# A change to a kernel

A Trainium2 kernel in Tile. Each change is traced through the code before it is run; then its result is given, and at the end why.

## The inputs

From the reference program:

~~~python
D_MODEL = 1024
BATCH = 1
SEQ = 256
DEPTH = 1
CHUNK = 64
SG_BLOCK = 128
A_WIDTH = 1024
A_GROUPS = 8
A_GROUP_DIM = A_WIDTH // A_GROUPS
B_WIDTH = 1024
B_GROUPS = 8
CONV_WIDTH = 3
D_FF = 4 * D_MODEL
N_BRANCHES = 2
EPS = 1e-6
IN_COLS = 2 * A_WIDTH + 3 * B_WIDTH + N_BRANCHES * D_MODEL
D_MIX = D_MODEL
D_MLSTM = D_MIX // 2
D_MOBA = D_MIX - D_MLSTM
MLSTM_HEADS = 4
MLSTM_HEAD_DIM = D_MLSTM // MLSTM_HEADS
MLSTM_CHUNK = 64
CONV_WIDTH_2 = 4
MOBA_HEADS = 8
MOBA_HEAD_DIM = D_MOBA // MOBA_HEADS
MOBA_BLOCK = 256
MOBA_TOPK = 3
MOBA_Q_CHUNK = 32
N_GROUPS = 4
EXPERTS_PER_GROUP = 8
N_EXPERTS = N_GROUPS * EXPERTS_PER_GROUP
EXPERT_TOPK = 2
D_EXPERT = 512
MOE_ROW_BLOCK = 256
IN_COLS_2 = 4 * D_MLSTM + 2 * MLSTM_HEADS + 3 * D_MOBA
_drawn_inputs = setup_inputs
def setup_inputs(seed=0):
    out = dict(first_inputs(seed))
    for name, value in second_inputs(seed + 1).items():
        if name != "x":
            out[name + "_2"] = value
    return out
def setup_inputs(seed=0):
    import zlib
    import numpy as np
    out = dict(_drawn_inputs(seed))
    spreads = {}
    factors = {'b_gate': 8.0,
     'b_ada_2': 2.906,
     'g_norm1_2': 8.0,
     'b_conv_2': 8.0,
     'g_mlstm_head_2': 8.0,
     'g_norm2_2': 5.031,
     'b_router_group_2': 8.0,
     'b_router_expert_2': 8.0,
     'g_final_2': 2.86}
    for name, (base, spread) in spreads.items():
        noise = np.random.default_rng([zlib.crc32(name.encode()), seed]).standard_normal(out[name].shape)
        drawn = base * np.exp(spread * noise) if base else spread * noise
        out[name] = __import__('jax').numpy.asarray(drawn.astype(out[name].dtype))
    for name, factor in factors.items():
        out[name] = (out[name] * factor).astype(out[name].dtype)
    return out
~~~

## The kernel

This version passes the check below. Parts that the changes do not touch are left out, as marked.

~~~python
from contextlib import ExitStack
import concourse.bass as bass
import concourse.tile as tile
from concourse import mybir
from concourse._compat import with_exitstack
F32 = mybir.dt.float32
F32R = mybir.dt.float32r
I32 = mybir.dt.int32
U32 = mybir.dt.uint32
AF = mybir.ActivationFunctionType
OP = mybir.AluOpType
AX = mybir.AxisListType
PSUM = bass.MemoryType.PSUM
EPS = 1e-6
D = 1024
T = 256
NE = 32
NP = NE // 2
CAP = 64
NR = 40
NB = 4
PL = 1
PRM = {}
# ... lines 24 to 28 left out
NPRM = _off
CST = {}
_off = 0
for _n, _w in (("ident", 128), ("ones", 1), ("tri", 128), ("iota", 64),
               ("iota32", 32), ("grp32", 32), ("sel", 32), ("amask", 128)):
    CST[_n] = (_off, _w)
    _off += _w
NCST = _off
class Half:
    def __init__(self, src, users, pieces):
        self.src, self.users, self.pieces = src, users, pieces
        self.tile = self.mate = None
    @property
    def v(self):
        return self.tile.rearrange("p (k c) -> p k c", k=4)
class Group:
    def __init__(self, slot, mode, act, k0, banks, first, last, evac):
        self.slot, self.nk, self.mode, self.act = slot, 4 * len(slot), mode, act
        self.k0, self.banks, self.first, self.last, self.evac = k0, banks, first, last, evac
# ... lines 48 to 50 left out
def tile_fused(ctx: ExitStack, tc: tile.TileContext, I, out, dbg=None):
# ... lines 52 to 54 left out
    cp = ctx.enter_context(tc.tile_pool(name="const", bufs=1))
    ap_ = ctx.enter_context(tc.tile_pool(name="acts", bufs=1))
    wp = ctx.enter_context(tc.tile_pool(name="wring", bufs=1))
    cv = ctx.enter_context(tc.tile_pool(name="conv", bufs=1))
    tp = ctx.enter_context(tc.tile_pool(name="tmp", bufs=4))
    sm = ctx.enter_context(tc.tile_pool(name="small", bufs=2))
    pp = ctx.enter_context(tc.tile_pool(name="psum", bufs=1, space=PSUM))
    ctx.enter_context(tc.manual_schedule())
    def dump(name, t):
        if name in dbg:
            sp.dma_start(dbg[name], t)
    def bank(i):
        return pp.tile([128, 512], F32, tag=f"P{i}", name=f"P{i}")
    def big(tag, shape, dt=F32):
        return ap_.tile(list(shape), dt, tag=tag, name=tag)
    def tmp(shape=(128, 2, 256), dt=F32):
        return tp.tile(list(shape), dt, tag="t", name="t")
    def small(shape, dt=F32, name="s", bufs=2):
        return sm.tile(list(shape), dt, tag=name, name=name, bufs=bufs)
    def v2(ps):
        return ps.rearrange("p (j t) -> p j t", j=2)
    cst = cp.tile([128, NCST], F32, name="cst")
    prm = cp.tile([128, NPRM], F32, name="prm")
    xT = big("X", (128, 8, 256))
    area_c = big("C", (128, 8 * 259))
    wlo_all = [cv.tile([128, 2, 2, 512], F32R, tag=f"WL{i}", name="wlo") for i in range(2)]
    rw = cp.tile([128, 8, NR], F32, name="rw")
    brow = cp.tile([128, NR], F32, name="brow")
    misc = cp.tile([128, 4], F32, name="misc")
# ... lines 84 to 87 left out
    sc_ = cp.tile([128, 8], F32, name="sc")
    mod = cp.tile([128, 48], F32, name="mod")
    G1 = cp.tile([128, 8], F32, name="G1")
    G2 = cp.tile([128, 8], F32, name="G2")
    gq = cp.tile([128, 8, 2], F32, name="gq")
    def C(n):
        o, w = CST[n]
        return cst[:, o:o + w]
    ident, tri, iota = C("ident"), C("tri"), C("iota")
    ones = C("ones").to_broadcast([128, 128])
    def V(n, i):
        return prm[:, PRM[n] + i:PRM[n] + i + 1]
    def pv(n):
        return prm[:, PRM[n]:PRM[n] + 8]
    def modv(i):
        return mod[:, 8 * i:8 * i + 8]
    loads = []
    state = {"next": 0}
    free = []
    def issue(tag, pl=wp):
        if state["next"] >= len(loads):
            free.append((tag, pl))
            return
        s = loads[state["next"]]
        state["next"] += 1
        fill(s, tag, pl)
    def fill(s, tag, pl, also=()):
        s.tile = pl.tile([128, 2048], F32, tag=tag, name=tag)
# ... lines 116 to 128 left out
    def use(s):
        s.users -= 1
        if s.users == 0:
            issue(s.tag, s.pool)
    def add_slot(src, users, pieces=1):
        s = [Half(src[i], users, pieces) for i in range(2)]
        loads.extend(s)
        return s
    steps = []
    convd = {}
    late = []
    def fn(f, *a):
        steps.append(("f", lambda: f(*a)))
    def group(g, hooks=None):
        hooks = hooks or {}
        for kp in range(g.nk // 2):
            steps.append(("u", g, kp))
            for f in hooks.get(kp, ()):
                steps.append(("f", f))
    def conv(j, units):
# ... lines 149 to 156 left out
        hi = cv.tile([128, 2, 512], F32R, tag="whi", name="whi", bufs=NB)
# ... lines 158 to 200 left out
    def split(*parts):
        for hi, lo, src in parts:
            act.activation(hi, src, AF.Copy)
        for hi, lo, src in parts:
            dve.tensor_tensor(lo, src, hi.bitcast(F32), op=OP.subtract)
    def half_of(name, m, t):
        return A[name][0][:, m:m + 2, :], A[name][1][:, m:m + 2, :], t
    def newton(y, v, w, iters):
        a = small([128, w], name=f"nwa{w}")
        b = small([128, w], name=f"nwb{w}")
        for _ in range(iters):
            dve.tensor_tensor(a, y, y, op=OP.mult)
            dve.scalar_tensor_tensor(b, a, -0.5, v, op0=OP.mult, op1=OP.mult)
            dve.scalar_tensor_tensor(y, b, 1.5, y, op0=OP.add, op1=OP.mult)
    def rsqrt(v, w, use_act=False):
        y = small([128, w], name=f"rs{w}", bufs=3)
        if use_act:
            q = small([128, w], name=f"rsq{w}")
            act.activation(q, v, AF.Sqrt)
            dve.reciprocal(y, q)
            newton(y, v, w, 1)
# ... lines 222 to 227 left out
    def diag(r):
        dg = tmp((128, 2, 128))
        for n in range(2):
            dve.tensor_scalar(dg[:, n, :], ident, r[:, n:n + 1], None, op0=OP.mult)
        return dg
    def bcast_tok(r, b, dg=None):
        dg = dg or diag(r)
        ps = bank(b)
        pe.matmul(ps[:, 0:256], ones, dg.rearrange("p n t -> p (n t)"), start=True, stop=True)
        return ps[:, 0:256]
    def keep(ps):
        act.activation(rb1, ps, AF.Copy)
        return rb1
    def tok_mm(ps, sq, k, rhs, first, last):
        for n in range(2):
            pe.matmul(ps[:, n * 128:(n + 1) * 128], sq[:, n * 128:(n + 1) * 128], rhs,
                      start=first and n == 0, stop=last, skip_group_check=True)
    def mean_eps(ps, scale, eps, name):
        v = small([128, 2], name=name)
        dve.tensor_scalar(v, ps[:, 0:256:128], scale, eps, op0=OP.mult, op1=OP.add)
        return v
    def mac(e, y, z, w):
        if e is pool:
            pool.tensor_scalar(pmac, z, w, None, op0=OP.mult)
            pool.tensor_tensor(y, y, pmac, op=OP.add)
        else:
            dve.scalar_tensor_tensor(y, z, w, y, op0=OP.mult, op1=OP.add)
    A = {}
    st = {}
    def pair(tag, name):
        A[name] = tuple(big(f"{tag}{i}", (128, 8, 256), F32R) for i in range(2))
    def h_of(n):
        return lambda: A[n]
    MM = [0, 1, 2]
    mmi = [0]
    def mmb(n=2):
        r = []
        for _ in range(n):
            r.append(MM[mmi[0] % len(MM)])
            mmi[0] += 1
        return r
# ... lines 269 to 271 left out
        def op(k):
            w = s[k // 4].v[:, k % 4, :]
            if k == 0:
                dve.tensor_scalar(adac, w, sc_[:, 0:1], None, op0=OP.mult)
            else:
                dve.scalar_tensor_tensor(adac, w, sc_[:, k:k + 1], adac, op0=OP.mult, op1=OP.add)
            if k % 4 == 3:
                use(s[k // 4])
        def turn():
            sl["ar"] = small([128, 4, 4], name="ar", bufs=1)
            t = tmp((128, 16, 32))
            dve.transpose(t.rearrange("p b c -> p (b c)"), adac)
            dve.tensor_reduce(sl["ar"].rearrange("p f q -> p (f q)"), t, AX.X, OP.add)
        def fin():
            ps = bank(3)
            for q in range(4):
                pe.matmul(ps[32 * q:32 * q + 32, 0:4], C("sel"), sl["ar"][:, :, q], start=True, stop=True,
                          skip_group_check=True, tile_position=(0, 32 * q))
            ba = PRM["bada"]
            dve.tensor_tensor(mod[:, 4 * i:4 * i + 4], ps[:, 0:4], prm[:, ba + 4 * i:ba + 4 * i + 4], op=OP.add)
        return [(s[k // 4], lambda k=k: op(k)) for k in range(8)] + [(s[1], turn, 1), (s[1], lambda: None, 1), (s[1], fin)]
    def ada_pe(i, r):
        if (i, r) == (4, 0):
            st["adaps"] = bank(3)
        ps = st["adaps"]
        s = sl["ada", i][r]
        for q in range(4):
            k = 4 * r + q
            pe.matmul(ps[32 * q:32 * q + 32, :], cwin[:, k, 31 - i:63 - i], s.v[:, q, :], start=(i, r) == (4, 0),
                      stop=(i, r) == (5, 1), skip_group_check=True, tile_position=(0, 32 * q))
        use(s)
    def ada_pe_out1():
        st["adasb"] = tmp((128, 512))
        act.activation(st["adasb"], st["adaps"], AF.Copy)
    def ada_pe_out2(b):
        po = bank(b)
        for f in range(4):
            pe.matmul(po[:, f * 32:(f + 1) * 32], st["adasb"][:, f * 128:(f + 1) * 128], C("sel"),
                      start=f == 0, stop=True, skip_group_check=True)
        ba = PRM["bada"]
        o = po[:, 0:128].rearrange("p (f i) -> p i f", f=4)[:, 4:6, :]
        dve.tensor_tensor(mod[:, 16:24].rearrange("p (i f) -> p i f", f=4), o,
                          prm[:, ba + 16:ba + 24].rearrange("p (i f) -> p i f", f=4), op=OP.add)
# ... lines 315 to 333 left out
    def ev_xs(ch):
        def f(ps):
            if ch == 0:
                st["zx"] = area_c[:, 0:8 * 258].rearrange("p (k t) -> p k t", k=8)
                pool.memset(st["zx"][:, :, 0:2], 0.0)
            for j in range(2):
                m = 4 * ch + 2 * j
                dve.tensor_tensor(st["zx"][:, m:m + 2, 2:258], v2(ps[j]),
                                  st["rxb"][:, None, :].to_broadcast([128, 2, 256]), op=OP.mult)
        return f
# ... lines 344 to 359 left out
    def ev_u(ch):
        def f(ps):
            if ch == 0:
                pair("E", "a")
            ts = [tmp() for j in range(2)]
            for j, t in enumerate(ts):
                act.activation(t, v2(ps[j]), AF.Gelu)
            for j, t in enumerate(ts):
                m = 4 * ch + 2 * j
                dve.tensor_tensor(t, t, st["mx"][:, m:m + 2, :], op=OP.mult)
            split(*(half_of("a", 4 * ch + 2 * j, t) for j, t in enumerate(ts)))
        return f
# ... lines 372 to 386 left out
    def ev_sig(ch, tag, name, off):
        def f(ps):
            if ch == 0:
                st[name] = big(tag, (128, 8, 256))
            for m4 in range(4):
                m = 4 * ch + m4
                act.activation(st[name][:, m, :], ps[m4 // 2][:, (m4 % 2) * 256:(m4 % 2 + 1) * 256], AF.Sigmoid,
                               bias=V("bgate", off + m))
        return f
    def ev_bg(ch):
        def f(ps):
            if ch == 0:
                pair("F", "c")
            ts = [tmp() for j in range(2)]
            for j, t in enumerate(ts):
                m = 4 * ch + 2 * j
                dve.tensor_tensor(t, v2(ps[j]), st["y"][:, m:m + 2, :], op=OP.mult)
            split(*(half_of("c", 4 * ch + 2 * j, t) for j, t in enumerate(ts)))
        return f
    def ev_pa(ch):
        def f(ps):
            for j in range(2):
                m = 4 * ch + 2 * j
                s = st["sga"][:, m:m + 2, :]
                dve.tensor_tensor(s, v2(ps[j]), s, op=OP.mult)
        return f
    def ev_pb(ch):
        def f(ps):
            if ch == 0:
                pair("H", "m")
            ts = [tmp() for j in range(2)]
            for j, t in enumerate(ts):
                m = 4 * ch + 2 * j
                dve.tensor_tensor(t, v2(ps[j]), st["sgb"][:, m:m + 2, :], op=OP.mult)
                dve.tensor_tensor(t, t, st["sga"][:, m:m + 2, :], op=OP.add)
            split(*(half_of("m", 4 * ch + 2 * j, t) for j, t in enumerate(ts)))
        return f
    def ev_wo(ch):
        def f(ps):
            if ch == 0:
                pair("E", "xg")
            for j in range(2):
                m = 4 * ch + 2 * j
                x1 = xT[:, m:m + 2, :]
                dve.tensor_tensor(x1, v2(ps[j]), x1, op=OP.add)
                for i in (m, m + 1):
                    act.activation(A["xg"][0][:, i, :], xT[:, i, :], AF.Copy, scale=V("gff", i))
            for i in range(4 * ch, 4 * ch + 4):
                dve.scalar_tensor_tensor(A["xg"][1][:, i, :], xT[:, i, :], V("gff", i),
                                         A["xg"][0][:, i, :].bitcast(F32), op0=OP.mult, op1=OP.subtract)
            for j in range(2):
                m = 4 * ch + 2 * j
                x1 = xT[:, m:m + 2, :]
                if m == 0:
                    st["sqs"] = big("B", (128, 2, 256))
# ... lines 442 to 447 left out
    def ff_norm1():
        ps = bank(4)
        for j in range(2):
            tok_mm(ps, st["sqs"][:, j, :], j, ones, j == 0, j == 1)
        st["rff"] = rsqrt(mean_eps(ps, 1.0 / D, EPS, "msff"), 2, True)
    def ff_norm2():
        st["rffb"] = keep(bcast_tok(st["rff"], 5, st["dg"]))
    def ev_f1(c):
        def f(ps):
            if c == 0:
                st["z"] = [big(f"H{i}", (128, 2, 4, 256), F32R) for i in range(2)]
            t4 = st["z"][c % 2]
            A["z", c] = (t4[:, 0], t4[:, 1])
            ts = [tmp() for j in range(2)]
            for j, t in enumerate(ts):
                dve.scalar_tensor_tensor(t, v2(ps[j]), 0.0, st["rffb"][:, None, :].to_broadcast([128, 2, 256]),
                                         op0=OP.max, op1=OP.mult)
            for t in ts:
                act.activation(t, t, AF.Square)
            split(*(half_of(("z", c), 2 * j, t) for j, t in enumerate(ts)))
        return f
    def ev_f2(ps):
        st["sq2"] = big("E0", (128, 8, 256))
        for j in range(2):
            x2 = xT[:, 2 * j:2 * j + 2, :]
            dve.tensor_tensor(x2, v2(ps[j]), x2, op=OP.add)
            act.activation(st["sq2"][:, 2 * j:2 * j + 2, :], x2, AF.Square)
    def ev_f2m(m, ps):
        x2 = xT[:, 4 + m, :]
        dve.tensor_tensor(x2, ps, x2, op=OP.add)
        act.activation(st["sq2"][:, 4 + m, :], x2, AF.Square)
        for k in {0: (), 2: (0, 1, 2, 4), 1: (3, 6), 3: (5,)}[m]:
            bn_sum(k)
    def g1_prep():
        pool.memset(gq, 1.0)
        dve.tensor_tensor(gq[:, :, 0], pv("gfin"), pv("gfin"), op=OP.mult)
        dve.tensor_scalar(gq[:, :, 0], gq[:, :, 0], EPS, None, op0=OP.add)
        dve.scalar_tensor_tensor(G1, modv(1), 1.0, pv("g1"), op0=OP.add, op1=OP.mult)
        dve.tensor_tensor(G1, G1, pv("gfin"), op=OP.mult)
    def bn_sum(m):
        if m == 0:
            st["psR"] = bank(4)
        for n in range(2):
            pe.matmul(st["psR"][:, n * 128:(n + 1) * 128], st["sq2"][:, m, n * 128:(n + 1) * 128],
                      gq[:, m, None, :].to_broadcast([128, 64, 2]), start=m == 0 and n == 0, stop=m == 7,
                      skip_group_check=True)
    def bn_r(i):
        v = small([128, 2], name="msR")
        dve.tensor_scalar(v, st["psR"][:, i:256:128], 1.0 / D, (EPS * EPS, EPS)[i], op0=OP.mult, op1=OP.add)
        st["R", i] = rsqrt(v, 2, True)
    def bn_hn():
        rb = bcast_tok(st["R", 0], 5)
        pair("F", "hn")
        ts = {}
        for k in range(9):
            if k < 8:
                ts[k] = tmp((128, 256))
                dve.scalar_tensor_tensor(ts[k], xT[:, k, :], G1[:, k:k + 1], rb, op0=OP.mult, op1=OP.mult)
                act.activation(A["hn"][0][:, k, :], ts[k], AF.Identity, bias=modv(0)[:, k:k + 1])
            if k:
                hi, lo = (x[:, k - 1, :] for x in A["hn"])
                dve.scalar_tensor_tensor(lo, ts.pop(k - 1), modv(0)[:, k - 1:k], hi.bitcast(F32),
                                         op0=OP.add, op1=OP.subtract)
            if k in (2, 4):
                conv(late[0], units)
                late.pop(0)
    def bn_xb1():
        st["r1b"] = keep(bcast_tok(st["R", 1], 4, st["dg"]))
    def bn_xb2(k0):
        for k in range(k0, k0 + 4):
            dve.scalar_tensor_tensor(xT[:, k, :], xT[:, k, :], V("gfin", k), st["r1b"], op0=OP.mult, op1=OP.mult)
    def conv_gates(j):
        hi = cv.tile([128, 8, 128], F32R, tag="whi", name="whi", bufs=NB)
        lo = wlo_all[(j + shift) % NB // 2][:, (j + shift) % 2].rearrange("p a (b c) -> p (a b) c", c=128)
        pool.memset(hi.bitcast(F32), 0.0)
        pool.memset(lo.bitcast(F32), 0.0)
        g = gw.rearrange("p (k a c) -> p k a c", k=8, a=2)
        h4 = hi[:, :, 0:64].rearrange("p k (a c) -> p k a c", a=2)[:, :, :, 0:4]
        l4 = lo[:, :, 0:64].rearrange("p k (a c) -> p k a c", a=2)[:, :, :, 0:4]
        act.activation(h4, g, AF.Copy)
        dve.tensor_tensor(l4, g, h4.bitcast(F32), op=OP.subtract)
        return hi, lo
    def mm_gates(w):
        whi, wlo = w
        hhi, hlo = A["hn"]
        ps = bank(7)
        for k in range(8):
            for i, (w_, a_) in enumerate(((whi, hhi), (whi, hlo), (wlo, hhi))):
                pe.matmul(ps[:, 0:256], w_[:, k, :], a_[:, k, :], start=k == 0 and i == 0,
                          stop=k == 7 and i == 2, skip_group_check=True)
        gt = tmp()
        st["gt"] = gt
        act.activation(gt[0:4, 0, :], ps[0:4, 0:256], AF.Identity, bias=misc[0:4, 1:2])
        act.activation(gt[0:4, 1, :], ps[32:36, 0:256], AF.Identity, bias=misc[0:4, 2:3])
    def gate_chain():
        gi, gf = st["gt"][0:4, 0, :], st["gt"][0:4, 1, :]
        e = tmp()
        ab, mn = e[0:4, 0, :], e[0:4, 1, :]
        act.activation(ab, gf, AF.Abs)
        act.activation(ab, ab, AF.Exp, scale=-1.0)
        act.activation(ab, ab, AF.Ln, bias=1.0)
        dve.tensor_scalar(mn, gf, 0.0, None, op0=OP.min)
        dve.tensor_tensor(mn, mn, ab, op=OP.subtract)
        o = tmp()
        on, cf = o[0:4, 0, :], o[0:4, 1, :]
        dve.memset(on, 1.0)
        dve.tensor_tensor_scan(cf, on, mn, 0.0, op0=OP.mult, op1=OP.add)
        r = tmp()
        a_, b_ = r[0:4, 0, :], r[0:4, 1, :]
        dve.tensor_tensor(a_, gi, cf, op=OP.subtract)
        dve.tensor_tensor_scan(b_, on, a_, 0.0, op0=OP.mult, op1=OP.max)
        nm = mn
        dve.scalar_tensor_tensor(nm, cf, -1.0, b_, op0=OP.mult, op1=OP.subtract)
        st["rows"] = (a_, b_, nm)
    def gate_tr():
        a_, b_, nm = st["rows"]
        ps = bank(3)
        for i, r in ((0, a_), (1, nm)):
            for n in range(2):
                c = 8 * i + 4 * n
                pe.transpose(ps[:, c:c + 4], r[:, n * 128:(n + 1) * 128], ident[0:4, 0:4])
        aT = small([128, 8], name="aT")
        act.activation(aT, ps[:, 0:8], AF.Copy)
        st["aT"], st["enp"] = aT, ps
    def gate_w():
        b_, aT = st["rows"][1], st["aT"]
        st["sc"] = big("E0", (128, 4, 384))
        for hh in range(2):
            pb = bank(5 + hh)
            for j in range(2):
                h = 2 * hh + j
                pe.matmul(pb[:, j * 256:(j + 1) * 256], ident[0:4, h:h + 1].to_broadcast([4, 128]), b_,
                          start=j == 0, stop=True, skip_group_check=True)
            for j in range(2):
                h = 2 * hh + j
                w = st["sc"][:, h, :]
                dve.tensor_scalar(w[:, 0:256], pb[:, j * 256:(j + 1) * 256], aT[:, h:h + 1], 0.0,
                                  op0=OP.subtract, op1=OP.max)
                dve.tensor_scalar(w[:, 256:384], pb[:, j * 256 + 128:(j + 1) * 256], aT[:, 4 + h:5 + h], 0.0,
                                  op0=OP.subtract, op1=OP.max)
    def gate_exp():
        st["en"] = small([128, 8], name="en")
        act.activation(st["en"], st["enp"][:, 8:16], AF.Exp)
        for h in range(4):
            w = st["sc"][:, h, :]
            act.activation(w, w, AF.Exp, scale=-1.0)
            wv = w.rearrange("p (b t) -> p b t", b=3)[:, 0::2, :]
            pool.affine_select(wv, wv, pattern=[[0, 2], [1, 128]], compare_op=OP.is_ge, fill=0.0,
                               base=0, channel_multiplier=-1)
    def ev_qk(ch):
        def f(ps):
            if ch == 0:
                st["zq"] = area_c[:, 0:8 * 259].rearrange("p (k t) -> p k t", k=8)
                pool.memset(st["zq"][:, :, 0:3], 0.0)
                st["qk"] = big("B", (128, 8, 256))
            zq = st["zq"]
            for j in range(2):
                m = 4 * ch + 2 * j
                act.activation(zq[:, m:m + 2, 3:259], v2(ps[j]), AF.Copy)
            for m in range(4 * ch, 4 * ch + 4):
                e = pool if m % 4 == 3 else dve
                y = st["qk"][:, m, :]
                e.tensor_scalar(y, zq[:, m, 3:259], V("wconv", 24 + m), V("bconv", m), op0=OP.mult, op1=OP.add)
                for k in (2, 1, 0):
                    mac(e, y, zq[:, m, k:k + 256], V("wconv", 8 * k + m))
        return f
    def qk_silu(ch):
        for j in range(2):
            y = st["qk"][:, 4 * ch + 2 * j:4 * ch + 2 * j + 2, :]
            act.activation(y, y, AF.Silu)
    def ev_vm(ps):
        st["vo"] = big("D", (128, 2, 1024))
        hq = [big(f"H{i}", (128, 2, 1024)) for i in range(2)]
        st["hq"] = [hq[i // 2][:, i % 2] for i in range(4)]
        vm = st["vo"][:, 0].rearrange("p (n d) -> p n d", n=2)
        for n in range(2):
            act.activation(vm[:, n, :], ps[n], AF.Copy)
    def ev_om(ps):
        for i in range(2):
            t = big(f"E{i}", (128, 2, 4, 256), F32R)
            A["mix", i] = (t[:, 0], t[:, 1])
        so = st["vo"][:, 1].rearrange("p (m t) -> p m t", m=4)
        for j in range(2):
            act.activation(so[:, 2 * j:2 * j + 2, :], v2(ps[j]), AF.Sigmoid)
        ts = [tmp() for j in range(2)]
        for h in range(4):
            dve.scalar_tensor_tensor(ts[h // 2][:, h % 2], st["hq"][3][:, h * 256:(h + 1) * 256], V("gml", h),
                                     so[:, h, :], op0=OP.mult, op1=OP.mult)
        split(*(half_of(("mix", 0), 2 * j, t) for j, t in enumerate(ts)))
    def ev_a(i, scale):
        def f(ps):
            o = st["hq"][i].rearrange("p (m c) -> p m c", m=2)
            for j in range(2):
                act.activation(o[:, j, :], ps[j], AF.Copy, scale=scale)
        return f
    vm = lambda: st["vo"][:, 0].rearrange("p (n d) -> p n d", n=2)
    numS = lambda: st["hq"][3].rearrange("p (h t) -> p h t", h=4)
    def ml_s(h, b):
        ps = bank(b)
        q, k = st["qk"][:, h, :], st["qk"][:, 4 + h, :]
        pe.matmul(ps[:, 0:256], k[:, 0:128], q, start=True, stop=True, skip_group_check=True)
        pe.matmul(ps[:, 256:384], k[:, 128:256], q[:, 128:256], start=False, stop=True, skip_group_check=True)
        w = st["sc"][:, h, :]
        dve.scalar_tensor_tensor(w, ps[:, 0:384], 128 ** -0.5, w, op0=OP.mult, op1=OP.mult)
    def ml_num(hh, b, bd):
        ps = bank(b)
        pd = bank(bd)
        st["num", hh], st["den", hh] = ps, pd
        for j in range(2):
            h = 2 * hh + j
            w = st["sc"][:, h, :]
            o = ps[:, j * 256:(j + 1) * 256]
            pe.matmul(o, vm()[:, 0, h * 128:(h + 1) * 128], w[:, 0:256], start=j == 0, stop=False,
                      skip_group_check=True)
            pe.matmul(o[:, 128:256], vm()[:, 1, h * 128:(h + 1) * 128], w[:, 256:384], start=False, stop=True,
                      skip_group_check=True)
        for j in range(2):
            h = 2 * hh + j
            w = st["sc"][:, h, :]
            pe.matmul(pd[:, j * 128:(j + 1) * 128], w[:, 0:128], ones, start=j == 0, stop=True, skip_group_check=True)
            o = pd[:, 256 + j * 128:256 + (j + 1) * 128]
            pe.matmul(o, w[:, 128:256], ones, start=False, stop=False, skip_group_check=True)
            pe.matmul(o, w[:, 256:384], ones, start=False, stop=True, skip_group_check=True)
        pv_ = ps.rearrange("p (j t) -> p j t", j=2)
        act.activation(numS()[:, 2 * hh:2 * hh + 2, :], pv_, AF.Copy)
        sq = tmp()
        act.activation(sq, pv_, AF.Square)
        st["sqm", hh] = sq
        if hh == 0:
            st["dn"] = small([128, 2, 4], name="dn")
        dn = st["dn"][:, :, 2 * hh:2 * hh + 2]
        d = pd[:, 0:512:128].rearrange("p (n j) -> p n j", n=2)
        e = st["en"].rearrange("p (n h) -> p n h", n=2)[:, :, 2 * hh:2 * hh + 2]
        dve.scalar_tensor_tensor(dn, d, -1.0, e, op0=OP.mult, op1=OP.max)
        dve.tensor_tensor(dn, d, dn, op=OP.max)
    def ml_ssq(hh, b):
        ps = bank(b)
        sq = st["sqm", hh]
        for j in range(2):
            for n in range(2):
                c = n * 256 + j * 128
                pe.matmul(ps[:, c:c + 128], sq[:, j, n * 128:(n + 1) * 128], ones, start=j == 0 and n == 0, stop=True,
                          skip_group_check=True)
        if hh == 0:
            st["vq"] = small([128, 2, 4], name="vq")
        dve.tensor_scalar(st["vq"][:, :, 2 * hh:2 * hh + 2], ps[:, 0:512:128].rearrange("p (n j) -> p n j", n=2),
                          1.0 / 128, None, op0=OP.mult)
    def ml_scale():
        v = st["vq"].rearrange("p n h -> p (n h)")
        dn = st["dn"].rearrange("p n h -> p (n h)")
        d2 = small([128, 8], name="d2")
        dve.tensor_tensor(d2, dn, dn, op=OP.mult)
        dve.scalar_tensor_tensor(v, d2, EPS, v, op0=OP.mult, op1=OP.add)
        st["rm"] = rsqrt(v, 8)
    def ml_rows(b):
        ps = bank(b)
        for n in range(2):
            pe.transpose(ps[0:4, n * 128:(n + 1) * 128], st["rm"][:, 4 * n:4 * n + 4], ident)
        r = tmp()
        st["srow"] = r[0:4, 0, :]
        act.activation(st["srow"], ps[0:4, 0:256], AF.Copy)
    def ml_fin(hh, b):
        ps = bank(b)
        for j in range(2):
            h = 2 * hh + j
            pe.matmul(ps[:, j * 256:(j + 1) * 256], ident[0:4, h:h + 1].to_broadcast([4, 128]), st["srow"],
                      start=j == 0, stop=True, skip_group_check=True)
        ns = numS()[:, 2 * hh:2 * hh + 2, :]
        dve.tensor_tensor(ns, ps.rearrange("p (j t) -> p j t", j=2), ns, op=OP.mult)
# ... lines 717 to 737 left out
    def at_e(m):
        pss, mx = st["s", m]
        sums = small([128, 2, 2], name="sums", bufs=4)
        sms = []
        for hh, ps in enumerate(pss):
            h = 2 * m + hh
            s = st["sm0"][:, h, :] if h < 5 else st["sm1"][:, h - 5, :]
            for n, c in ((0, slice(0, 256)), (1, slice(256, 384))):
                act.activation(s[:, c], ps[:, c], AF.Exp, bias=mx[:, hh, n + 1:n + 2], accum_out=sums[:, hh, n:n + 1])
            sms.append(s)
        st["p", m] = (sms, sums)
    def at_n(m):
        sms, sums = st["p", m]
        dve.reciprocal(sums, sums)
        for hh, s in enumerate(sms):
            e = pool if hh else dve
            for n, c in ((0, slice(0, 256)), (1, slice(256, 384))):
                e.tensor_scalar(s[:, c], s[:, c], sums[:, hh, n:n + 1], None, op0=OP.mult)
        st["p", m] = sms
# ... lines 757 to 767 left out
                dve.tensor_copy(s, ps[:, 0:384])
            st["pT", m].append(s)
    def at_o(m, b):
        va = st["hq"][2].rearrange("p (n c) -> p n c", n=2)
        ps = bank(b)
        for hh in range(2):
            t = st["pT", m][hh]
            r = slice(64 * hh, 64 * hh + 64)
            c = slice(m * 128 + 64 * hh, m * 128 + 64 * hh + 64)
            pe.matmul(ps[r, 0:256], va[:, 0, c], t[:, 0:256], start=True, stop=False, skip_group_check=True,
                      tile_position=(0, 64 * hh))
            pe.matmul(ps[r, 128:256], va[:, 1, c], t[:, 256:384], start=False, stop=True, skip_group_check=True,
                      tile_position=(0, 64 * hh))
        split((A["mix", 1][0][:, m, :], A["mix", 1][1][:, m, :], ps[:, 0:256]))
    def ev_wo2(m, ps):
        if m == 0:
            st["sqx"] = [tmp() for j in range(4)]
        dve.scalar_tensor_tensor(xT[:, m, :], ps, modv(2)[:, m:m + 1], xT[:, m, :], op0=OP.mult, op1=OP.add)
        act.activation(st["sqx"][m // 2][:, m % 2, :], xT[:, m, :], AF.Square)
    def rt_sum(k):
        if k == 0:
            st["psl"] = bank(3)
        ps = st["psl"]
        for n in range(2):
            t = slice(n * 128, (n + 1) * 128)
            pe.matmul(ps[:, n * NR:(n + 1) * NR], xT[:, k, t], rw[:, k, :], start=k == 0 and n == 0, stop=k == 7,
                      skip_group_check=True)
        for n in range(2):
            t = slice(n * 128, (n + 1) * 128)
            pe.matmul(ps[:, 2 * NR + n:2 * NR + n + 1], st["sqx"][k // 2][:, k % 2, t], C("ones"),
                      start=False, stop=k == 7, skip_group_check=True)
    def mm_last(g, w):
        ahi, alo = g.act()
        for m in (0, 2, 1, 3):
            o = g.prev.ps[m // 2][:, (m % 2) * 256:(m % 2 + 1) * 256]
            c = slice(m * 128, (m + 1) * 128)
            for k in range(4):
                whi, wlo = w[k // 2]
                for i, (x, a) in enumerate(((whi, ahi), (whi, alo), (wlo, ahi))):
                    pe.matmul(o, x[:, k % 2, c], a[:, k, :], start=False, stop=k == 3 and i == 2, skip_group_check=True)
            g.evac(m, o)
    def ev_ch1(m, ps):
        ev_wo2(4 + m, ps)
        for k in {0: (0, 1), 2: (2, 3, 4), 1: (6,), 3: (5, 7)}[m]:
            rt_sum(k)
    def rt_bias():
        ps = bank(6)
        for k in range(8):
            pe.matmul(ps[:, 0:NR], modv(3)[:, k:k + 1].to_broadcast([128, 128]), rw[:, k, :], start=k == 0, stop=k == 7)
        st["psb"] = ps
    def rt_prep():
        dve.tensor_tensor(brow, st["psb"][:, 0:NR], brow, op=OP.add)
        dve.tensor_tensor(rw, rw, G2[:, :, None].to_broadcast([128, 8, NR]), op=OP.mult)
    def sq_table():
        act.activation(small([128, 1], name="sq0"), C("ones"), AF.Sqrt)
    I128 = [128, 2, 32]
    def router():
        ps = st["psl"]
        v = small([128, 2], name="msx")
        dve.tensor_scalar(v, ps[:, 2 * NR:2 * NR + 2], 1.0 / D, EPS, op0=OP.mult, op1=OP.add)
        r = rsqrt(v, 2, True)
        accs = [bank(4 + i) for i in range(4)]
        ht = big("E1", (128, 2, D))
        for q in range(4):
            n = q // 2
            for i in range(4):
                k = 4 * (q % 2) + i
                pe.matmul(accs[q][:, i * 128:(i + 1) * 128], xT[:, k, n * 128:(n + 1) * 128], ident,
                          start=i == 0, stop=False, skip_group_check=True)
            act.activation(ht[:, n, (q % 2) * 512:(q % 2 + 1) * 512], accs[q], AF.Copy, scale=r[:, n:n + 1])
        issue("X", ap_)
        rt = tmp((128, 512))
        lg = rt[:, 0:2 * NR].rearrange("p (n e) -> p n e", n=2)
        le, A1, A2, Am = (rt[:, 80 + 64 * i:144 + 64 * i].rearrange("p (n e) -> p n e", n=2) for i in range(4))
        dve.tensor_tensor(lg, ps[:, 0:2 * NR].rearrange("p (n e) -> p n e", n=2),
                          r[:, :, None].to_broadcast([128, 2, NR]), op=OP.mult)
        dve.tensor_tensor(lg, lg, brow[:, None, :].to_broadcast([128, 2, NR]), op=OP.add)
        g8 = small([128, 2, 8], name="g8", bufs=1)
        gx = small([128, 2, 8], U32, name="gx", bufs=1)
        e8 = small([128, 2, 8], name="e8", bufs=1)
        ex = small([128, 2, 8], U32, name="ex", bufs=1)
        for n in range(2):
            dve.max(g8[:, n, :], lg[:, n, 0:8])
        for n in range(2):
            dve.max_index(gx[:, n, :], g8[:, n, :], lg[:, n, 0:8])
        dve.tensor_tensor(le, C("grp32")[:, None, :].to_broadcast(I128), gx[:, :, 0:1].to_broadcast(I128),
                          op=OP.not_equal)
        dve.scalar_tensor_tensor(le, le, -1e30, lg[:, :, 8:NR], op0=OP.mult, op1=OP.add)
        for n in range(2):
            dve.max(e8[:, n, :], le[:, n, :])
        for n in range(2):
            dve.max_index(ex[:, n, :], e8[:, n, :], le[:, n, :])
        for i, a in enumerate((A1, A2)):
            dve.tensor_tensor(a, C("iota32")[:, None, :].to_broadcast(I128), ex[:, :, i:i + 1].to_broadcast(I128),
                              op=OP.is_equal)
        dve.tensor_tensor(Am, A1, A2, op=OP.add)
        pr = bank(3)
        pe.matmul(pr[:, 0:32], tri, Am[:, 0, :], start=True, stop=True, skip_group_check=True)
        pe.matmul(pr[:, 32:64], ones, Am[:, 0, :], start=False, stop=False, skip_group_check=True)
        pe.matmul(pr[:, 32:64], tri, Am[:, 1, :], start=False, stop=True, skip_group_check=True)
        rk = cp.tile(I128, F32, name="rk")
        dve.tensor_tensor(rk, pr[:, 0:64].rearrange("p (n e) -> p n e", n=2), Am, op=OP.mult)
        st.update(ht=ht, rk=rk, g8=g8, lg=lg, e8=e8, A1=A1, A2=A2, Am=Am, accs=accs)
    def route_weights():
        g8, lg, e8 = st["g8"], st["lg"], st["e8"]
        ng = small([128, 2], name="ng", bufs=1)
        dve.tensor_scalar(ng, g8[:, :, 0], -1.0, None, op0=OP.mult)
        sg = small([128, 2], name="sg", bufs=1)
# ... lines 876 to 886 left out
        wt = cp.tile(I128, F32, name="wt")
# ... lines 888 to 892 left out
        for n in range(2):
            pe.matmul(pc[:, 0:32], ones, st["Am"][:, n, :], start=n == 0, stop=n == 1)
        cm = small([128, 1], name="cm", bufs=1)
        dve.tensor_reduce(cm, pc[:, 0:32], AX.X, OP.max)
# ... lines 897 to 901 left out
    ADA_AT = {8: 0, 11: 1, 14: 2, 17: 3, 20: 6, 23: 7, 25: 8, 28: 9, 30: 10, 32: 11}
    nslot = [0]
    def next_slot(*a):
        i = ADA_AT.get(nslot[0])
        if i is not None:
            adaq.extend(ada_ops(i))
        nslot[0] += 1
        return add_slot(*a)
    def add_group(slot, mode, actn, evac, hooks=None):
        group(Group(slot, mode, h_of(actn), 0, mmb(), True, True, evac), hooks)
    def both(slots, mode, actn, ev, hooks=None):
        for ch in range(2):
            add_group(slots(ch), mode, actn, ev(ch), (hooks or {}).get(ch))
    def s_in(g):
        return lambda ch: next_slot(I["w_in"][g, ch], 2, 2 if g == 1 else 1)
    def s_sq(n):
        return lambda ch: next_slot(I[n][ch], 2)
# ... lines 919 to 922 left out
    group(gx[0], {0: [lambda: st.update(dg=diag(st["rx"])), lambda: ev_v(0)(gv[0].ps)],
                  1: [lambda: ev_v(1)(gv[1].ps)], 2: [lambda: x_bc()], 3: [lambda: ev_xs(0)(gx[0].ps)]})
    group(gx[1], {0: [lambda: x_h(0)], 1: [lambda: x_h(2)],
                  2: [lambda: x_h(4), lambda: mix(0), lambda: mix(1)],
                  3: [lambda: x_h(6), lambda: mix(2), lambda: mix(3)]})
    MM[:] = [0, 1, 4, 5, 6, 7, 2]
    both(s_in(0), "F", "h", ev_u, {0: {0: [lambda: ev_xs(1)(gx[1].ps)]}})
    both(s_in(3), "F", "h", ev_cg)
    fn(lambda: st.update(ada=True))
    both(s_in(5), "F", "h", lambda ch: ev_sig(ch, "D", "sga", 0))
    both(s_in(2), "F", "h", ev_bg)
    both(s_sq("w_proj_a"), "F", "a", ev_pa)
    both(s_in(6), "F", "h", lambda ch: ev_sig(ch, "B", "sgb", 8))
    both(s_sq("w_proj_b"), "F", "c", ev_pb)
    fn(lambda: st.update(ada=False))
    both(s_sq("w_out"), "F", "m", ev_wo)
    MM[:] = [0, 1, 2]
    mmi[0] = 0
    acc = {}
    def f1(c, hooks=None):
        add_group(next_slot(I["w_ff1"][c], 2), "F", "xg", ev_f1(c), hooks)
    def f2(c):
        s = next_slot(I["w_ff2"][c], 2)
        for ch in range(2):
            g = Group([s[ch]], "L" if (c, ch) == (7, 1) else "F", h_of(("z", c)), 0, [4 + 2 * ch, 5 + 2 * ch], c == 0,
                      c == 7, (ev_f2, ev_f2m)[ch])
            g.prev = acc.get(ch)
            acc[ch] = g
            group(g)
    g0 = Group(next_slot(I["w_ff1"][0], 2), "F", h_of("xg"), 0, [6, 7], True, True, None)
    group(g0, {1: [ff_norm1], 2: [lambda: st.update(dg=diag(st["rff"]))]})
    f1(1, {0: [ff_norm2, lambda: ev_f1(0)(g0.ps)]})
    for c in range(8):
        if c == 6:
            fn(g1_prep)
        if 0 < c < 7:
            f1(c + 1)
        f2(c)
        if c == 0:
            fn(lambda: st.update(ada=True))
    for i in (4, 5):
        sl["ada", i] = add_slot(I["w_ada"][i], 1)
    sl["q"] = add_slot(I["w_in2"][0], 2)
    fn(ada_pe, 4, 0)
    fn(bn_sum, 7)
    fn(bn_r, 0)
    fn(ada_pe, 4, 1)
    fn(ada_pe, 5, 0)
    fn(bn_hn)
    fn(ada_pe, 5, 1)
    fn(rt_bias)
    fn(ada_pe_out1)
    fn(bn_r, 1)
    fn(lambda: st.update(dg=diag(st["R", 1])))
    def s_2(i):
        return add_slot(I["w_in2"][i], 2)
    def g2_prep():
        dve.scalar_tensor_tensor(G2, modv(4), 1.0, pv("g2"), op0=OP.add, op1=OP.mult)
    add_group(sl["q"], "F", "hn", ev_qk(0), {
        2: [lambda: ada_pe_out2(3)], 3: [g2_prep, rt_prep]})
    steps.append(("u", Gates, 0))
    fn(gate_chain)
    add_group(s_2(1), "F", "hn", ev_qk(1), {
        1: [bn_xb1], 3: [gate_tr, lambda: bn_xb2(0)]})
    add_group(s_2(2), "T", "hn", ev_vm, {
        0: [gate_w], 1: [lambda: qk_silu(0), lambda: qk_silu(1)], 2: [gate_exp], 3: [lambda: ml_s(0, 6), lambda: ml_s(1, 7)]})
    add_group(s_2(4), "F", "hn", ev_a(0, 0.125), {
        0: [lambda: ml_s(2, 3), lambda: ml_s(3, 4)], 1: [lambda: bn_xb2(4), lambda: issue("M", ap_), lambda: dump("xb", xT)],
        2: [lambda: ml_num(0, 5, 6)], 3: [lambda: ml_num(1, 7, 3)]})
    add_group(s_2(5), "F", "hn", ev_a(1, 1.0), {
        0: [lambda: ml_ssq(0, 4)], 1: [lambda: ml_ssq(1, 5), ml_scale], 3: [lambda: ml_rows(6)]})
    add_group(s_2(3), "F", "hn", ev_om, {
        0: [lambda: ml_fin(0, 7), lambda: ml_fin(1, 3), lambda: at_s(0, 4, 5)], 1: [lambda: at_e(0), lambda: at_s(1, 6, 7)],
        2: [lambda: at_n(0), lambda: at_e(1), lambda: at_s(2, 3, 4)],
        3: [lambda: at_n(1), lambda: at_e(2), lambda: at_s(3, 5, 6), lambda: issue("H0", ap_)]})
    add_group(s_2(6), "T", "hn", ev_a(2, 1.0), {
        0: [lambda: at_n(2), lambda: at_e(3)], 1: [lambda: at_t(0, 7, 3), lambda: at_n(3)],
        2: [lambda: at_t(1, 4, 5)], 3: [lambda: at_t(2, 6, 7)]})
    wb = [[0, 1], [2, 7]]
    prev = {}
    def ev_ch0(ps):
        for m in range(4):
            ev_wo2(m, ps[m // 2][:, (m % 2) * 256:(m % 2 + 1) * 256])
    for h in range(2):
        s = add_slot(I["w_out2"][h], 2)
        for ch in range(2):
            last = (h, ch) == (1, 1)
            g = Group([s[ch]], "L" if last else "F", h_of(("mix", h)), 0, wb[ch], h == 0, h == 1,
                      (ev_ch0, ev_ch1)[ch] if h else None)
            g.prev = prev.get(ch)
            prev[ch] = g
            group(g, {
                (0, 0): {0: [lambda: issue("F0", ap_), lambda: issue("F1", ap_), lambda: at_t(3, 3, 4),
                             lambda: at_o(0, 5)],
                         1: [lambda: issue("C", ap_), lambda: at_o(1, 6), lambda: at_o(2, 3)]},
                (0, 1): {0: [lambda: at_o(3, 4), lambda: issue("H1", ap_), lambda: issue("B", ap_),
                             lambda: issue("D", ap_)], 1: [lambda: issue("E0", ap_)]},
                (1, 0): {0: [sq_table], 1: [lambda: issue("WL0", cv)]},
                (1, 1): {}}[h, ch])
    fn(issue, "WL1", cv)
    fn(router)
    for p in range(NP):
        for nm in ("w_gate", "w_up", "w_down"):
            hv = [[Half(I[nm][e][i], 1, 1) for i in range(2)] for e in (2 * p, 2 * p + 1)]
            sl[nm, 2 * p], sl[nm, 2 * p + 1] = hv
            loads.extend(hv[j][i] for i in range(2) for j in range(2))
    last = loads[-2:]
    last[0].mate, last[1].mate = last[1], last[0]
    dve.memset(warm, 0.0)
    pw = bank(7)
    for i in range(4):
        pe.matmul(pw[:, 0:448], warm[:, 0:128], warm, start=True, stop=True)
    sp.dma_start(prm, I["prm"])
    state["next"] = 2
    for i in range(2):
        fill(loads[i], f"w{i}", wp, [(xT[:, 4 * i + 2 * q:4 * i + 2 * q + 2, :],
                                      I["xT"][:, 4 * i + 2 * q:4 * i + 2 * q + 2, :]) for q in range(2)])
    for i in range(2, 6):
        issue(f"w{i}")
    xtok = big("B", (128, 2, D))
    for n in range(2):
        sp.dma_start(xtok[:, n, :], I["x"][0, n * 128:(n + 1) * 128, :])
    sp.dma_start(cst, I["cst"])
    wb2 = big("E0", (128, 2, 8, 128))
    st["wsT"], st["bsb"] = wb2[:, 0], wb2[:, 1]
    sp.dma_start(wb2[:, 0], I["w_sT"])
    sp.dma_start(wb2[:, 1], I["b_s"].to_broadcast([128, 1024]).rearrange("p (g i) -> p g i", g=8))
    issue("w6")
    issue("w7")
    issue("w8")
    pool.memset(misc, 0.0)
    pool.dma_start(gw, I["w_gates"])
    pool.dma_start(rw, I["w_router"])
    pool.dma_start(brow, I["b_router"].to_broadcast([128, NR]))
    pool.dma_start(misc[0:4, 1:3], I["b_gates"])
    pool.memset(cwin, 0.0)
    act.activation(sc_, pv("c"), AF.Silu)
    pool.tensor_copy(cwin[:, :, 31], sc_)
    pair("F", "xg")
    units = [(s[1], s[2]) for s in steps if s[0] == "u"]
    shift = -len(units) % NB
    def x_g(k0):
        for k in range(k0, k0 + 2):
            hi, lo = A["xg"][0][:, k, :], A["xg"][1][:, k, :]
            act.activation(hi, xT[:, k, :], AF.Copy, scale=V("gmix", k))
            dve.scalar_tensor_tensor(lo, xT[:, k, :], V("gmix", k), hi.bitcast(F32), op0=OP.mult, op1=OP.subtract)
    for i in range(NB):
        conv(i, units)
        x_g(2 * i)
    def x_ss():
        ss = small([128, 2], name="ssx")
        act.activation(area_c[:, 0:D], xtok[:, 0], AF.Square, accum_out=ss[:, 0:1])
        dve.scalar_tensor_tensor(area_c[:, D:2 * D], xtok[:, 1], 1.0, xtok[:, 1], op0=OP.mult, op1=OP.mult,
                                 accum_out=ss[:, 1:2])
        vx = small([128, 2], name="msx0")
        dve.tensor_scalar(vx, ss, 1.0 / D, EPS, op0=OP.mult, op1=OP.add)
        st["rx"] = rsqrt(vx, 2)
    def x_bc():
        st["rxb"] = keep(bcast_tok(st["rx"], 3, st["dg"]))
        pool.memset(st["wsT"][64:128, :, 0:64], 0.0)
        pair("H", "h")
    def x_h(k0):
        for k in range(k0, k0 + 2, 2):
            t = tmp()
            pool.tensor_tensor(t, xT[:, k:k + 2, :], st["rxb"][:, None, :].to_broadcast([128, 2, 256]), op=OP.mult)
            for i in range(2):
                hi = A["h"][0][:, k + i, :]
                act.activation(hi, t[:, i, :], AF.Copy, scale=V("gmix", k + i))
                dve.scalar_tensor_tensor(A["h"][1][:, k + i, :], t[:, i, :], V("gmix", k + i), hi.bitcast(F32),
                                         op0=OP.mult, op1=OP.subtract)
# ... lines 1093 to 1110 left out
    oot, xt, yw, g2row = (cv.tile([128, 1024], F32, tag="whi", name="whi", bufs=NB) for i in range(4))
# ... lines 1112 to 1114 left out
    def slots(v):
        return v.rearrange("p (n e s) -> p n e s", n=2, e=2)
    def onehot(p):
        for n in range(2):
            dve.tensor_tensor(slots(oo)[:, n], iota[:, None, :].to_broadcast([128, 2, 64]),
                              st["rk"][:, n, 2 * p:2 * p + 2, None].to_broadcast([128, 2, 64]), op=OP.is_equal)
            if CAP < 64:
                dve.memset(slots(oo)[:, n, :, CAP:], 0.0)
    def weighted(p):
        for n in range(2):
            pool.tensor_tensor(slots(ow)[:, n], slots(oo)[:, n],
                               st["wt"][:, n, 2 * p:2 * p + 2, None].to_broadcast([128, 2, 64]), op=OP.mult)
# ... lines 1127 to 1140 left out
    def row_of(cols, dst, b):
        for c in range(2):
            dg = tmp((128, 4, 128))
            for i in range(4):
                k = 4 * c + i
                dve.tensor_scalar(dg[:, i, :], ident, cols[:, k:k + 1], None, op0=OP.mult)
            ps = bank(b[c])
            pe.matmul(ps, ones, dg.rearrange("p k f -> p (k f)"), start=True, stop=True)
            act.activation(dst[:, c * 512:(c + 1) * 512], ps, AF.Copy)
    def up(p, nm, i, ps):
        es = (2 * p, 2 * p + 1)
        for k in range(4 * i, 4 * i + 4):
            for j, e in enumerate(es):
                pe.matmul(ps[64 * j:64 * j + 64, :], xt[:, k, 64 * j:64 * j + 64], sl[nm, e][i].v[:, k % 4, :],
                          start=k == 0, stop=k == 7, skip_group_check=True, tile_position=(0, 64 * j))
        for e in es:
            use(sl[nm, e][i])
    def turn_weights(p):
        po = bank(1)
        for n in range(2):
            pe.transpose(po[:, n * 128:(n + 1) * 128], ow[:, n * 128:(n + 1) * 128], ident)
        act.activation(owT[p % 2], po[:, 0:256], AF.Copy)
    def turn_hidden(hs, hT):
        ph = bank(0)
        for k in range(4):
            pe.transpose(ph[:, k * 128:(k + 1) * 128], hs[:, k * 128:(k + 1) * 128], ident)
        dve.tensor_copy(hT.rearrange("p k s -> p (k s)"), ph)
    def down(p, hT, c, cs=slice(0, 512)):
        es = (2 * p, 2 * p + 1)
        py = bank(2 + c)
        for k in range(4):
            for j, e in enumerate(es):
                pe.matmul(py[64 * j:64 * j + 64, cs], hT[:, k, 64 * j:64 * j + 64], sl["w_down", e][c].v[:, k, cs],
                          start=k == 0, stop=k == 3, skip_group_check=True, tile_position=(0, 64 * j))
        o = slice(512 * c + cs.start, 512 * c + cs.stop)
        dve.tensor_tensor(yw[:, o], py[:, cs], g2row[:, o], op=OP.mult)
    def combine(p, c, cs=slice(0, 512)):
        for n in range(2):
            pe.matmul(accs[2 * n + c][:, cs], owT[p % 2][:, n * 128:(n + 1) * 128],
                      yw[:, 512 * c + cs.start:512 * c + cs.stop], start=False, stop=p == NP - 1, skip_group_check=True)
    def overflow():
        cnt = nc.values_load(st["cnt"][0:1, 0:1], min_val=0, max_val=T)
        with tc.If(cnt > CAP):
            tg, pl = free[6]
            t = pl.tile([128, 2048], F32, tag=tg, name=tg)
# ... lines 1186 to 1188 left out
            with tc.For_i(0, NE, 1) as ei:
                wts = []
                for i, nm in enumerate(("w_gate", "w_up", "w_down")):
                    for hf in range(2):
                        tg, pl = free[2 * i + hf]
                        w = pl.tile([128, 2048], F32, tag=tg, name=tg)
# ... lines 1195 to 1248 left out
    for p in range(NP):
# ... lines 1250 to 1269 left out
        if p == NP - 2:
            tg, pl = free.pop()
            gfrow = pl.tile([128, 2048], F32, tag=tg, name=tg)
# ... lines 1273 to 1279 left out
        if last:
            tg, pl = free.pop()
            hT = pl.tile([128, 4, 128], F32, tag=tg, name=tg)
# ... lines 1283 to 1299 left out
    yg = pl.tile([128, 2, D], F32, tag=tg, name=tg)
    jk = gfrow[:, 1024:1536]
    parts = ((0, slice(0, 512)), (1, slice(0, 256)), (1, slice(256, 512)))
    ssf = small([128, 2, 3], name="ssf")
    act.activation(small([128, 1], name="sq0"), C("ones"), AF.Sqrt)
    down(p, hT, *parts[0])
    for i, (c, cs) in enumerate(parts):
# ... lines 1307 to 1327 left out
def layout(inputs):
    import numpy as np
    f = {k: np.asarray(v) for k, v in inputs.items()}
    def kpc(w):
        n = w.shape[1] // 512
        return np.ascontiguousarray(w.reshape(2, 4, 128, n, 512).transpose(3, 0, 2, 1, 4)).reshape(n, 2, 128, 2048)
    def rows(w):
        n = w.shape[0] // 512
        return np.ascontiguousarray(w.reshape(n, 4, 128, 2, 512).transpose(0, 3, 2, 1, 4)).reshape(n, 2, 128, 2048)
    def col(v):
        return np.asarray(v).reshape(-1, 128).T
    a = {"x": f["x"], "xT": np.ascontiguousarray(f["x"][0].T.reshape(8, 128, 256).transpose(1, 0, 2))}
    a["w_in"] = kpc(f["w_in"][0]).reshape(7, 2, 2, 128, 2048)
    for n in ("w_proj_a", "w_proj_b", "w_out"):
# ... lines 1342 to 1369 left out
    a["prm"] = np.ascontiguousarray(prm)
    cst = {"ident": np.eye(128, dtype=z), "ones": np.ones((128, 1), z),
           "tri": (r[:, None] <= r[None, :]).astype(z),
           "iota": np.broadcast_to(np.arange(1, 65, dtype=z), (128, 64)),
# ... lines 1374 to 1381 left out
def kernel(**inputs):
# ... lines 1383 to 1386 left out
    for name, a in layout(inputs).items():
        arrays[f"in_{name}_dram"] = a
        aps[name] = nc.dram_tensor(f"in_{name}_dram", a.shape, mybir.dt.from_np(a.dtype), kind="ExternalInput").ap()
    out = nc.dram_tensor("out_0_dram", (1, T, D), F32, kind="ExternalOutput").ap()
# ... lines 1391 to 1395 left out
~~~

## The check

Each version is built for the chip and then run in the instruction-level simulator with its race detector on. The run must end, and the outputs must be finite and agree with the reference within bounds. A version can fail by a data race, a semaphore race, a deadlock, NaN or inf, wrong values, a read of memory that it has not written, or a refusal by the build. The simulator fills memory that was never written with NaN and refuses most reads of bytes that still belong to an earlier tile. Tile gives a tile its slot at its first write; tiles of one tag take their slots in the order in which the code first writes them, while other ready work may be reordered; a deadlock over slots is found when the kernel is built.

## Change 1, to the kernel above

~~~diff
--- before.py
+++ after.py
@@ -539,6 +539,7 @@
         st["gt"] = gt
         act.activation(gt[0:4, 0, :], ps[0:4, 0:256], AF.Identity, bias=misc[0:4, 1:2])
         act.activation(gt[0:4, 1, :], ps[32:36, 0:256], AF.Identity, bias=misc[0:4, 2:3])
+        gate_chain()
     def gate_chain():
         gi, gf = st["gt"][0:4, 0, :], st["gt"][0:4, 1, :]
         e = tmp()
@@ -818,8 +819,8 @@
     def rt_prep():
         dve.tensor_tensor(brow, st["psb"][:, 0:NR], brow, op=OP.add)
         dve.tensor_tensor(rw, rw, G2[:, :, None].to_broadcast([128, 8, NR]), op=OP.mult)
-    def sq_table():
-        act.activation(small([128, 1], name="sq0"), C("ones"), AF.Sqrt)
+    def table(f):
+        act.activation(small([128, 1], name="sq0"), C("ones"), f)
     I128 = [128, 2, 32]
     def router():
         ps = st["psl"]
@@ -973,21 +974,22 @@
     fn(rt_bias)
     fn(ada_pe_out1)
     fn(bn_r, 1)
+    fn(table, AF.Ln)
     fn(lambda: st.update(dg=diag(st["R", 1])))
     def s_2(i):
         return add_slot(I["w_in2"][i], 2)
     def g2_prep():
         dve.scalar_tensor_tensor(G2, modv(4), 1.0, pv("g2"), op0=OP.add, op1=OP.mult)
     add_group(sl["q"], "F", "hn", ev_qk(0), {
-        2: [lambda: ada_pe_out2(3)], 3: [g2_prep, rt_prep]})
+        2: [bn_xb1, lambda: ada_pe_out2(3)], 3: [g2_prep, rt_prep]})
     steps.append(("u", Gates, 0))
-    fn(gate_chain)
     add_group(s_2(1), "F", "hn", ev_qk(1), {
-        1: [bn_xb1], 3: [gate_tr, lambda: bn_xb2(0)]})
+        1: [gate_tr], 2: [gate_w], 3: [gate_exp]})
     add_group(s_2(2), "T", "hn", ev_vm, {
-        0: [gate_w], 1: [lambda: qk_silu(0), lambda: qk_silu(1)], 2: [gate_exp], 3: [lambda: ml_s(0, 6), lambda: ml_s(1, 7)]})
+        0: [lambda: qk_silu(0)], 1: [lambda: qk_silu(1), lambda: bn_xb2(0)], 2: [lambda: bn_xb2(4)],
+        3: [lambda: ml_s(0, 6), lambda: ml_s(1, 7)]})
     add_group(s_2(4), "F", "hn", ev_a(0, 0.125), {
-        0: [lambda: ml_s(2, 3), lambda: ml_s(3, 4)], 1: [lambda: bn_xb2(4), lambda: issue("M", ap_), lambda: dump("xb", xT)],
+        0: [lambda: ml_s(2, 3), lambda: ml_s(3, 4)], 1: [lambda: issue("M", ap_), lambda: dump("xb", xT)],
         2: [lambda: ml_num(0, 5, 6)], 3: [lambda: ml_num(1, 7, 3)]})
     add_group(s_2(5), "F", "hn", ev_a(1, 1.0), {
         0: [lambda: ml_ssq(0, 4)], 1: [lambda: ml_ssq(1, 5), ml_scale], 3: [lambda: ml_rows(6)]})
@@ -1017,7 +1019,7 @@
                          1: [lambda: issue("C", ap_), lambda: at_o(1, 6), lambda: at_o(2, 3)]},
                 (0, 1): {0: [lambda: at_o(3, 4), lambda: issue("H1", ap_), lambda: issue("B", ap_),
                              lambda: issue("D", ap_)], 1: [lambda: issue("E0", ap_)]},
-                (1, 0): {0: [sq_table], 1: [lambda: issue("WL0", cv)]},
+                (1, 0): {0: [lambda: table(AF.Sqrt)], 1: [lambda: issue("WL0", cv)]},
                 (1, 1): {}}[h, ch])
     fn(issue, "WL1", cv)
     fn(router)
~~~

### Trace

1. The hunks in order.
- Hunk 1: `gate_chain()` is called at the end of `mm_gates`. Together the two touch tag "t" tiles `gt`, `e`, `o`, `r` and bank 7.
- Hunk 2: `sq_table` becomes `table(f)`, with the same `sq0` tile [128, 1].
- Hunk 3a: adds `table(AF.Ln)` after `bn_r(1)`. One more ScalarE op and one more `sq0` tile.
- Hunk 3b: `bn_xb1` (bank 4, `rb1`, `st["dg"]`) moves to q-group hook 2, and `fn(gate_chain)` goes.
- Hunk 3c: `gate_tr` (bank 3), `gate_w` (banks 5 and 6, tag E0) and `gate_exp` move to hooks 1, 2, 3 of `s_2(1)`.
- Hunk 3d: `qk_silu(0)` goes to `s_2(2)` hook 0. `qk_silu(1)` and `bn_xb2(0)` go to hook 1, `bn_xb2(4)` to hook 2.
- Hunk 4: the call site becomes `table(AF.Sqrt)`.

2. `table`. It reads `C("ones")`, SBUF fp32 loaded by `sp.dma_start(cst, ...)`, and writes a [128, 1] SBUF tile. Ln(1) = 0 is finite. Tag `sq0` has `bufs=2` and no reader, so each tile is released after its write. Its ScalarE neighbours are the Sqrt in `rsqrt` and the copies in `conv`, and neither touches `sq0`. Table loads are placed by the back end, as the Trainium skill's page "ScalarE: Activation LUTs" states.

3. Tag "t", `bufs=4`, in code order. Before the change the order was:
- a = `adasb` (last read by `ada_pe_out2`, q hook 2)
- b = `dg` (read by `bn_xb1` at `s_2(1)` hook 1)
- c = `gt`, d = `e`, then `o`, `r`

After the change b is read at q hook 2, ahead of the Gates unit. At the chain, a and b are both finished, so `gt`, `e`, `o`, `r` take the four slots. Can a slot wait close a cycle? The releasers of a and b are TensorE matmuls placed before the `mm_gates` matmuls, and they depend on nothing in the chain. Slot pressure falls.

`e` holds `nm` until `gate_tr`, and `r` holds `b_` until `gate_w`. Both reads now come earlier. `ev_qk` takes no `tmp`, so no "t" tile is requested between the chain and `gate_w`. The next request is `sq` in `ml_num`.

4. Where `mm_gates` runs relative to `ev_qk(0)`. The step loop and `unit_mm` are left out, so the point at which an evacuation is emitted is not printed. The printed passing schedule bounds it:
- `ml_num(0)` at `s_2(4)` hook 2 reads `vm()` from `ev_vm`, the previous group's evacuation.
- `at_o(0, 5)` at hook 0 of group (0, 0) reads `hq[2]` from `ev_a(2)`, also the previous group's evacuation.
- `ml_fin(0)` and `ml_fin(1)` at `s_2(3)` hook 0 precede `ev_om` of the same group.

The second case shows that an evacuation is emitted before the next group's hook 0. The chain and `ev_qk(0)` share no tile: the chain uses partitions 0:4 of "t" tiles, while `ev_qk` uses `area_c` and tag B. Their relative order changes only queue timing.

5. `qk_silu(0)` at `s_2(2)` hook 0 reads `st["qk"][:, 0:4]`, written by `ev_qk(0)` a full group earlier. `qk_silu(1)` stays at hook 1, and by step 4 `ev_qk(1)` precedes it. `ml_s(0)` and `ml_s(1)` at hook 3 read q heads 0, 1 and k rows 4, 5 after both Silu calls. Each half gets Silu exactly once.

6. Matmul group banks. With `MM[:] = [0, 1, 2]`, the `mmb()` banks lie in 0 to 2, so no `s_2` group holds bank 3, 4, 5, 6 or 7 open during the moved hooks.

7. Bank 4 for `bn_xb1`. The previous tile is `psR`, last read by `bn_r(1)` in `dve.tensor_scalar(v, st["psR"][:, i:256:128], ...)`, which comes before the q group. The F2 accumulators on banks 4 to 7 were evacuated by `ev_f2` and `ev_f2m` earlier still. `st["dg"]` is set by the `diag(st["R", 1])` step just before the q group. The matmul has `start=True, stop=True` over 256 columns. The next bank 4 user is `ml_s(3, 4)`.

8. `rb1` through `keep`. The earlier contents were `rffb`, whose last reader is `ev_f1(7)`, long finished. `r1b` is written at q hook 2 and read by `bn_xb2(0)` and `bn_xb2(4)` at `s_2(2)` hooks 1 and 2. No other `keep` call is printed in between.

`bn_xb2` rewrites `xT[:, 0:8]` once per k. The old `xT` is read by `bn_hn` before this, and the new `xT` is next used by `ev_wo2` and `rt_sum`. Whether `issue("M", ap_)` depends on `bn_xb2(4)` cannot be seen, because the owner of tag M is left out. `bn_xb2(4)` still precedes it in code.

9. Bank 3. The sequence is `adaps`, read by `ada_pe_out1`, then `po` in `ada_pe_out2(3)` at q hook 2, then `gate_tr`, then `ml_s(2, 3)` at `s_2(4)` hook 0. `gate_tr` writes columns 0:4, 4:8, 8:12 and 12:16. `aT` reads 0:8, and `gate_exp` reads `st["enp"][:, 8:16]` at `s_2(1)` hook 3, before the bank is taken again. `st["rows"]` is set inside `mm_gates`, and the Gates unit precedes `s_2(1)`, whose hook 1 comes two units later. The old code had `fn(gate_chain)` reading `st["gt"]` directly after that unit, so the unit's `mm_gates` is traced at its step.

10. Banks 5 and 6 in `gate_w`. Bank 5 held `rb` from `bn_hn`, and all eight reads ended there. Bank 6 holds `psb` from `rt_bias`, read by `rt_prep` at q hook 3, ahead of `s_2(1)` hook 2. For hh = 0, h = 0 writes columns 0:256 with start set, and h = 1 writes 256:512 with start clear. The first matmul cleared the bits of the whole bank, so the second overwrites, as the Trainium skill's page "PSUM — Partial Sum Buffer" describes. hh = 1 repeats this on bank 6. `ml_s(0, 6)` takes bank 6 a group later.

11. Tag E0. `sc` [128, 4, 384] replaces `sq2`, whose last reader is `bn_sum(7)`. The order is `gate_w` (writes 0:384), `gate_exp` (Exp and mask in place), then `ml_s` multiplies. That chain is unchanged apart from starting earlier. `aT` and `en` each have one live tile. On VectorE, `gate_w` reads one PSUM tensor plus a pointer scalar, as before. Its waits point back to `gate_tr` and the chain, both earlier in code.

12. The removed `fn(gate_chain)` carried no explicit wait, and Tile derives waits from tile accesses. Every moved reader still follows its writer in code order, and every slot request follows the last reader of the tile it displaces. Space does not grow, since `sq0` already existed.

13. Weighing. No printed line shows a fault. The riskiest new access is `bn_xb1` on bank 4 and `st["dg"]` at q hook 2. It is closed by `fn(bn_r, 1)` and the `diag` step standing before the q group. Next is `gate_w` on bank 6, closed by `rt_prep` at q hook 3. The remaining risk lies in left-out code: `tmp` use by queued ada work, and the lookahead of `conv`. The forecast is that this version passes.

Verdict before the run: it passes the check (chance of passing: 85 in 100).

### Result

The version passed the check.

## Why change 1 passed

A near version deadlocked:

~~~text
DeadlockException: Deadlock detected!
Tile w0_5093 (needed by I-5094, InstDMACopy from kernel.py::126) is waiting for a slot of tag 'w0' (without tag= or offset=, a tile's tag is its name) of pool 'wring' (bufs=1); all of that tag's slots are held by w0_4618.
Tile t_5086 (needed by I-5087, InstTensorTensor from kernel.py::558) is waiting for a slot of tag 't' (without tag= or offset=, a tile's tag is its name) of pool 'tmp' (bufs=4); all of that tag's slots are held by t_4900, t_5074, t_5077, t_5083.
If the tiles on a line above must be live at the same time, raise bufs= for their tag or give some of them another tag.
  line 1393, in kernel: with tile.TileContext(nc) as tc:
~~~

From that version to this one:

~~~diff
--- before.py
+++ after.py
@@ -982,10 +982,10 @@
         dve.scalar_tensor_tensor(G2, modv(4), 1.0, pv("g2"), op0=OP.add, op1=OP.mult)
     add_group(sl["q"], "F", "hn", ev_qk(0), {
-        2: [lambda: ada_pe_out2(3)], 3: [g2_prep, rt_prep]})
+        2: [bn_xb1, lambda: ada_pe_out2(3)], 3: [g2_prep, rt_prep]})
     steps.append(("u", Gates, 0))
     add_group(s_2(1), "F", "hn", ev_qk(1), {
         1: [gate_tr], 2: [gate_w], 3: [gate_exp]})
     add_group(s_2(2), "T", "hn", ev_vm, {
-        0: [bn_xb1, lambda: qk_silu(0)], 1: [lambda: qk_silu(1), lambda: bn_xb2(0)], 2: [lambda: bn_xb2(4)],
+        0: [lambda: qk_silu(0)], 1: [lambda: qk_silu(1), lambda: bn_xb2(0)], 2: [lambda: bn_xb2(4)],
         3: [lambda: ml_s(0, 6), lambda: ml_s(1, 7)]})
     add_group(s_2(4), "F", "hn", ev_a(0, 0.125), {
~~~

The tight place is tag "t" in pool `tmp`, `bufs=4`. `gate_chain` needs four tiles at once. The first write of `r`, `dve.tensor_tensor(a_, gi, cf, op=OP.subtract)`, reads `gt` and `o`, while `e` stays live because `nm` is later written over `mn` from `b_` in `r` and read by `gate_tr`. A fifth tile, `dg` from `diag(st["R", 1])`, lives until the matmul in `bn_xb1` reads it.

The near version put `bn_xb1` at `s_2(2)` hook 0, after `gate_tr` at `s_2(1)` hook 1. The message shows `t_5086`, needed by an `InstTensorTensor`, waiting on `t_4900`, `t_5074`, `t_5077` and `t_5083`. Counting on from line 539 of the first hunk, line 558 is that first write of `r`, so `t_5086` is `r`. The ids 5074, 5077 and 5083 have the spacing of `gt`, `e` and `o` in the code. The older `t_4900` is `dg`, the only "t" tile that the moved `bn_xb1` reads. `dg` is freed by a TensorE matmul queued behind the `gate_tr` transposes, and those read `a_` in `r`. That closes the cycle. The wait of `w0_5093` is likely a consequence.

The rule comes from the message: a tile waits while all slots of its tag are held. The order on TensorE comes from the code's hooks, which `tc.manual_schedule()` makes each engine keep as written.

The line `2: [bn_xb1, lambda: ada_pe_out2(3)]` frees `dg` and `adasb` before the Gates unit, so 4 tiles meet 4 slots. The original kernel was protected by `bn_xb1` at hook 1 preceding `gate_tr` at hook 3. Tile found the deadlock while building, so no program existed. A chip was not run.

The trace in hindsight. Step 3 decided it: it counted `gt`, `e`, `o`, `r` against four slots and placed the releasers of `adasb` and `dg` ahead of the `mm_gates` matmuls. Step 13 named `bn_xb1` as the riskiest access, but for bank 4 and for following the writer of `st["dg"]`; the near run shows the slot release mattered.

Steps 4, 5 and 9 inferred emission order from printed lines, without the left-out step loop and `unit_mm`. Step 2's "copies in `conv`" rested on left-out lines. The pass settles, for the build and simulator, the doubts about tag M, ada `tmp` use and the `conv` lookahead.

To carry over. When a change reorders hooks around tiles that share a tag with fixed `bufs`, count the tiles live at each first write. Check that the instruction freeing the needed slot is not queued on its engine behind one that reads the waiting tile.
